# A change to a kernel

A Trainium2 kernel in Tile for eight cores. Each change is traced through the code before it is run; then its result is given, and at the end why.

## The reference

~~~python
import jax, jax.numpy as jnp
from jax import lax
import numpy as np
D_MODEL = 2048
BATCH = 1
SEQ = 256
DEPTH = 2
PLE_DIM = 256
N_MIXERS = 2
RET_HEADS = 8
RET_QK_DIM = D_MODEL // RET_HEADS
RET_V_DIM = 2 * D_MODEL // RET_HEADS
RET_PROJ = 2 * RET_HEADS * RET_QK_DIM + 2 * RET_HEADS * RET_V_DIM
RET_CHUNK = 128
ROPE_BASE = 10000.0
POOL_WIDTH = 2 * D_MODEL
POOL_WINDOWS = (2, 4, 8, 16)
POOL_GROUPS = len(POOL_WINDOWS)
POOL_GROUP_DIM = POOL_WIDTH // POOL_GROUPS
N_RET_LAYERS = (DEPTH + 1) // 2
N_POOL_LAYERS = DEPTH // 2
NORM_EPS = 1e-6
GN_EPS = 1e-5
kernel_name = "retnet_pool_interleaved_hybrid"
def rms_norm(x, gain):
    x32 = x.astype(jnp.float32)
    y = x32 * lax.rsqrt(jnp.mean(x32 * x32, axis=-1, keepdims=True) + NORM_EPS)
    return (y * gain.astype(jnp.float32)).astype(x.dtype)
def rotate_pairs(x, cos, sin):
    xr = x.reshape(x.shape[:-1] + (x.shape[-1] // 2, 2))
    x0, x1 = xr[..., 0], xr[..., 1]
    out = jnp.stack([x0 * cos - x1 * sin, x1 * cos + x0 * sin], axis=-1)
    return out.reshape(x.shape)
def retention_branch(xn, w_in, w_out):
    b, s, _ = xn.shape
    h, dk, dv, c = RET_HEADS, RET_QK_DIM, RET_V_DIM, RET_CHUNK
    n = s // c
    f32 = jnp.float32
    q, k, v, g = jnp.split(xn @ w_in, [h * dk, 2 * h * dk, 2 * h * dk + h * dv], axis=-1)
    q = q.reshape(b, s, h, dk).astype(f32)
    k = k.reshape(b, s, h, dk).astype(f32)
    v = v.reshape(b, s, h, dv).astype(f32)
    pos = jnp.arange(s, dtype=f32)
    freq = ROPE_BASE ** (-jnp.linspace(0.0, 1.0, dk // 2, dtype=f32))
    ang = pos[:, None] * freq[None, :]
    cos = jnp.cos(ang)[None, :, None, :]
    sin = jnp.sin(ang)[None, :, None, :]
    q = rotate_pairs(q, cos, sin)
    k = rotate_pairs(k, cos, sin) * (dk ** -0.5)
    log_gamma = jnp.log1p(-(2.0 ** (-5.0 - jnp.arange(h, dtype=f32))))
    idx = jnp.arange(c, dtype=f32)
    diff = idx[:, None] - idx[None, :]
    inner_decay = jnp.where(diff[None] >= 0,
                            jnp.exp(jnp.maximum(diff, 0.0)[None] * log_gamma[:, None, None]),
                            0.0)
    q_decay = jnp.exp((idx + 1.0)[:, None] * log_gamma[None, :])
    k_decay = jnp.exp((c - 1.0 - idx)[:, None] * log_gamma[None, :])
    chunk_decay = jnp.exp(c * log_gamma)
    qc = q.reshape(b, n, c, h, dk)
    kc = k.reshape(b, n, c, h, dk)
    vc = v.reshape(b, n, c, h, dv)
    scores = jnp.einsum('bnihd,bnjhd->bnhij', qc, kc) * inner_decay
    y_inner = jnp.einsum('bnhij,bnjhv->bnihv', scores, vc)
    def step(state, inp):
        q_n, k_n, v_n = inp
        y = jnp.einsum('bihd,bhdv->bihv', q_n, state) * q_decay[None, :, :, None]
        state = state * chunk_decay[None, :, None, None] + jnp.einsum(
            'bjhd,bjhv->bhdv', k_n * k_decay[None, :, :, None], v_n)
        return state, y
    state0 = jnp.zeros((b, h, dk, dv), f32)
    _, y_cross = lax.scan(step, state0, (jnp.moveaxis(qc, 1, 0), jnp.moveaxis(kc, 1, 0),
                                         jnp.moveaxis(vc, 1, 0)))
    y = (y_inner + jnp.moveaxis(y_cross, 0, 1)).reshape(b, s, h, dv)
    mu = jnp.mean(y, axis=-1, keepdims=True)
    var = jnp.mean(jnp.square(y - mu), axis=-1, keepdims=True)
    y = ((y - mu) * lax.rsqrt(var + GN_EPS)).reshape(b, s, h * dv).astype(xn.dtype)
    return (jax.nn.silu(g) * y) @ w_out
def pool_branch(xn, w_in, w_group, scale, w_out):
    b, s, _ = xn.shape
    u, g = jnp.split(xn @ w_in, 2, axis=-1)
    u32 = u.astype(jnp.float32)
    csum = jnp.cumsum(u32, axis=1)
    t = jnp.arange(s)
    outs = []
    for gi, w in enumerate(POOL_WINDOWS):
        lo, hi = gi * POOL_GROUP_DIM, (gi + 1) * POOL_GROUP_DIM
        c_g = csum[..., lo:hi]
        c_lag = jnp.pad(c_g, ((0, 0), (w, 0), (0, 0)))[:, :s]
        cnt = jnp.minimum(t + 1, w).astype(jnp.float32)[None, :, None]
        outs.append((c_g - c_lag) / cnt - u32[..., lo:hi])
    d = jnp.stack(outs, axis=2).astype(xn.dtype)
    mixed = jnp.einsum('bsgc,gce->bsge', d, w_group).reshape(b, s, POOL_WIDTH) * scale
    return (mixed * jax.nn.silu(g)) @ w_out
def setup_float32(seed: int = 0) -> dict:
    key = jax.random.key(0)
    ks = jax.random.split(key, 16)
    nrm = jax.random.normal
    f32 = jnp.float32
    x = nrm(ks[0], (BATCH, SEQ, D_MODEL), f32)
    p = nrm(ks[1], (DEPTH, BATCH, SEQ, PLE_DIM), f32)
    ret_norm = 1.0 + 0.02 * nrm(ks[2], (N_RET_LAYERS, D_MODEL), f32)
    ret_w_in = nrm(ks[3], (N_RET_LAYERS, D_MODEL, RET_PROJ), f32) * D_MODEL ** -0.5
    ret_w_out = nrm(ks[4], (N_RET_LAYERS, RET_HEADS * RET_V_DIM, D_MODEL), f32) * (RET_HEADS * RET_V_DIM) ** -0.5
    pool_norm = 1.0 + 0.02 * nrm(ks[5], (N_POOL_LAYERS, D_MODEL), f32)
    pool_w_in = nrm(ks[6], (N_POOL_LAYERS, D_MODEL, 2 * POOL_WIDTH), f32) * D_MODEL ** -0.5
    pool_w_group = nrm(ks[7], (N_POOL_LAYERS, POOL_GROUPS, POOL_GROUP_DIM, POOL_GROUP_DIM), f32) * POOL_GROUP_DIM ** -0.5
    pool_scale = 1.0 + 0.1 * nrm(ks[8], (N_POOL_LAYERS, POOL_WIDTH), f32)
    pool_w_out = nrm(ks[9], (N_POOL_LAYERS, POOL_WIDTH, D_MODEL), f32) * POOL_WIDTH ** -0.5
    ple_norm = 1.0 + 0.02 * nrm(ks[10], (DEPTH, D_MODEL), f32)
    ple_w_gate = nrm(ks[11], (DEPTH, D_MODEL, D_MODEL), f32) * D_MODEL ** -0.5
    ple_w_proj = nrm(ks[12], (DEPTH, PLE_DIM, D_MODEL), f32) * PLE_DIM ** -0.5
    final_norm = 1.0 + 0.02 * nrm(ks[13], (D_MODEL,), f32)
    return {"x": x, "p": p, "ret_norm": ret_norm, "ret_w_in": ret_w_in, "ret_w_out": ret_w_out,
            "pool_norm": pool_norm, "pool_w_in": pool_w_in, "pool_w_group": pool_w_group,
            "pool_scale": pool_scale, "pool_w_out": pool_w_out, "ple_norm": ple_norm,
            "ple_w_gate": ple_w_gate, "ple_w_proj": ple_w_proj, "final_norm": final_norm}
def reference_float32(x, p, ret_norm, ret_w_in, ret_w_out, pool_norm, pool_w_in, pool_w_group,
              pool_scale, pool_w_out, ple_norm, ple_w_gate, ple_w_proj, final_norm):
    h = x
    for i in range(DEPTH):
        j = i // N_MIXERS
        if i % N_MIXERS == 0:
            h = h + retention_branch(rms_norm(h, ret_norm[j]), ret_w_in[j], ret_w_out[j])
        else:
            h = h + pool_branch(rms_norm(h, pool_norm[j]), pool_w_in[j], pool_w_group[j],
                                pool_scale[j], pool_w_out[j])
        gate = jax.nn.sigmoid(rms_norm(h, ple_norm[i]) @ ple_w_gate[i])
        h = h + gate * (p[i] @ ple_w_proj[i])
    return rms_norm(h, final_norm)
_drawn_inputs = setup_float32
def setup_float32(seed=0):
    import zlib
    import numpy as np
    out = dict(_drawn_inputs(seed))
    spreads = {}
    factors = {'ret_norm': 2.847, 'pool_norm': 5.36, 'ple_norm': 50.847, 'final_norm': 7.686}
    for name, (base, spread) in spreads.items():
        noise = np.random.default_rng([zlib.crc32(name.encode()), seed]).standard_normal(out[name].shape)
        drawn = base * np.exp(spread * noise) if base else spread * noise
        out[name] = __import__('jax').numpy.asarray(drawn.astype(out[name].dtype))
    for name, factor in factors.items():
        out[name] = (out[name] * factor).astype(out[name].dtype)
    return out
def setup_inputs():
    return {k: jnp.asarray(v).astype(jnp.bfloat16) for k, v in setup_float32(0).items()}
def reference(**inputs):
    out = reference_float32(**{k: v.astype(jnp.float32) for k, v in inputs.items()})
    return jax.tree.map(lambda v: v.astype(jnp.bfloat16), out)
~~~

## The kernel

This version passes the check below.

~~~python
import numpy as np
import ml_dtypes
import concourse.bass as bass
import concourse.tile as tile
from concourse import mybir
from concourse.libnrt import ArmIdentity
from concourse.replica_groups import get_dma_mask_from_physical
BF = mybir.dt.bfloat16
F32 = mybir.dt.float32
ALU = mybir.AluOpType
ACTF = mybir.ActivationFunctionType
P = 128
D = 2048
S = 256
DK = 256
DV = 512
HEADS = 8
NEPS = 1e-6
GEPS = 1e-5
WINDOWS = (2, 4, 8, 16)
DEPTH = 4
ALL8 = ("core_a", "core_b", "hbm")
GROUPS = [list(range(8))]
ARMS = [ArmIdentity(i, n=128) for i in range(128)]
LOG = {a.logical: i for i, a in enumerate(ARMS)}
PAS = {a.logical: a.pa for a in ARMS}
def input_shard_spec():
    return {
        "ret_w_out": (None, None, ALL8),
        "pool_norm": (None, ALL8),
        "pool_w_group": (None, ("core_a", "core_b"), None, "hbm"),
        "pool_scale": (None, ALL8),
        "pool_w_out": (None, None, ALL8),
        "ple_norm": (None, ALL8),
        "ple_w_gate": (None, None, ALL8),
        "ple_w_proj": (None, None, ALL8),
        "final_norm": (ALL8,),
    }
def _rope_tables():
    freq = 10000.0 ** (-np.linspace(0.0, 1.0, DK // 2, dtype=np.float32))
    ang = freq.astype(np.float32)[:, None] * np.arange(S, dtype=np.float32)[None, :]
    cs = np.stack([np.cos(ang.astype(np.float64)), np.sin(ang.astype(np.float64))], axis=1)
    return np.ascontiguousarray(cs.astype(ml_dtypes.bfloat16))
def _core_tables():
    lg = np.log1p(-(2.0 ** (-5.0 - np.arange(HEADS, dtype=np.float64))))
    s = np.arange(P)[:, None]
    t = np.arange(P)[None, :]
    d0 = (t - s).astype(np.float64)
    out = np.zeros((HEADS, P, 416), np.float64)
    for r in range(HEADS):
        w = WINDOWS[r // 2]
        inside = (s <= t) & (s > t - w)
        eye = np.eye(P)
        out[r, :, 0:128] = np.where(d0 >= 0, np.exp(np.maximum(d0, 0) * lg[r]), 0.0) * DK ** -0.5
        out[r, :, 128:256] = np.exp((d0 + P) * lg[r]) * DK ** -0.5
        out[r, :, 256:384] = inside / w - eye
        out[r, :, 384:400] = (inside / np.minimum(t + 1, w) - eye)[:, 0:16]
        out[r, :, 400:416] = ((s > t + P - w) / w)[:, 0:16]
    return np.ascontiguousarray(out.astype(ml_dtypes.bfloat16))
class Stream:
    def __init__(self):
        self.now = 0.0
        self.jobs = []
        self.n = 0
    def later(self, delay, fn):
        self.n += 1
        self.jobs.append((self.now + delay, self.n, fn))
        self.jobs.sort()
    def step(self, ns):
        self.now += ns
        while self.jobs and self.jobs[0][0] <= self.now:
            self.jobs.pop(0)[2]()
    def flush(self):
        while self.jobs:
            t, _, fn = self.jobs.pop(0)
            self.now = max(self.now, t)
            fn()
def kernel(tc, ins, outs):
    nc = tc.nc
    out = outs[0]
    rope_c = nc.inline_tensor(_rope_tables(), name="rope_c")
    core_c = nc.inline_tensor(_core_tables(), name="core_c")
    ET = mybir.EngineType
    with (
        tc.sbuf_pool(name="sb", bufs=1) as sb,
        tc.psum_pool(name="ps", bufs=1) as ps,
        tc.manual_schedule(engines={ET.PE, ET.SP, ET.Activation, ET.DVE, ET.Pool}),
    ):
        def T(shape, dt=BF, name=None, tag=None, bufs=1):
            return sb.tile(shape, dt, name=name, tag=tag or name, bufs=bufs)
        mmn = [0]
        def mmps(shape):
            mmn[0] += 1
            return ps.tile(shape, F32, name=f"mm{mmn[0]}", tag="mm", bufs=5)
        def tpps(shape):
            mmn[0] += 1
            return ps.tile(shape, BF, name=f"tp{mmn[0]}", tag="tp", bufs=3)
        st = Stream()
        def mm(o, l, r, start, stop):
            nc.tensor.matmul(o, l, r, start=start, stop=stop)
            st.step(r.free_size() / 1.95 if hasattr(r, "free_size") else 130)
        zr = [[T([P, 8, 256], name=f"zr{h}{e}") for e in range(2)] for h in range(2)]
        hr = [[[T([P, 8, 65], F32, name=f"hr{x}{h}{c}") for c in range(2)] for h in range(2)] for x in range(2)]
        hr += hr
        z2r = zr
        dr = [T([P, 512], name=f"dr{h}") for h in range(2)]
        shared = [t[:] for a in zr for t in a]
        shared += [t[:] for x in hr[:2] for a in x for t in a] + [t[:] for t in dr]
        flight = []
        waiting = []
        SYNC = mybir.DependencyInfo(mybir.DependencyClass.Sync, mybir.DependencyReason.DATA)
        def hold(event):
            waiting.append([event, None])
        def event(name, inst):
            for w in waiting:
                if w[0] == name:
                    tc.add_manual_dep(w[1].ins, inst.ins.name, SYNC, reason="exchange first")
        def ld(o, i, gated=True, eng=None):
            ins_ = (eng or nc.sync).dma_start(out=o, in_=i)
            if gated and len(flight) >= DEPTH:
                tc.add_manual_dep(ins_.ins, flight[-DEPTH].ins.name, SYNC, reason="queue depth")
            for w in waiting:
                if w[1] is None:
                    w[1] = ins_
            if gated is not None:
                flight.append(ins_)
        xx = T([P, 2, 4096], name="xx")
        xs = xx[:, 0, :].rearrange("p (h d) -> p h d", h=2)
        xT = xx[:, 1, :].rearrange("p (j s) -> p j s", s=S)
        xv = ins["x"][0].rearrange("(h p) d -> p h d", p=P)
        wz = T([P, 512], name="wz")
        nc.vector.memset(wz[:], 0.0)
        onesq = T([P, P], name="onesq")
        nc.vector.memset(onesq[:], 1.0)
        mhalf = T([P, 1], F32, name="mhalf")
        nc.vector.memset(mhalf[:], -0.5)
        ident = T([P, P], name="ident")
        nc.gpsimd.affine_select(out=ident[:], in_=onesq[:], pattern=[[-1, P]], compare_op=ALU.is_equal,
                                fill=0.0, base=0, channel_multiplier=1)
        def ldx(c0, c1):
            ld(xs[:, :, c0 * 128:c1 * 128], xv[:, :, c0 * 128:c1 * 128], False)
        ldx(0, 4)
        gst = T([16, P], name="gst")
        ld(gst[:], ins["ret_norm"][0].rearrange("(j p) -> j p", p=P), False)
        ldx(4, 8)
        pid = nc.sync.partition_id()
        hb = pid % 2
        pidp = nc.gpsimd.partition_id()
        pida = nc.scalar.partition_id()
        wq = T([P, 16, 256], name="wq")
        wk = T([P, 16, 256], name="wk")
        wv = T([P, 16, 512], name="wv")
        wg = T([P, 16, 512], name="wg")
        win = ins["ret_w_in"][0].rearrange("(j p) c -> p j c", p=P)
        def ldqk(j0, j1, eng, me, gated):
            js = slice(j0, j1)
            ld(wq[:, js, :], win[:, js, bass.ds(me * 256, 256)], gated, eng)
            ld(wk[:, js, :], win[:, js, bass.ds(me * 256 + 2048, 256)], gated, eng)
        ldqk(0, 2, nc.scalar, pida, False)
        ldqk(2, 4, nc.scalar, pida, False)
        for j0, j1 in ((4, 6), (6, 8), (8, 12), (12, 16)):
            if j0 >= 8:
                ldx(j0, j1)
            ldqk(j0, j1, nc.sync, pid, False)
        rope = T([P, 2, S], name="rope")
        ld(rope[:], rope_c[:, :, :])
        gst2 = T([10, P], name="gst2")
        fgr = T([1, 256], name="fgr")
        small = [(gst2[0:2, :], ins["pool_norm"][0].rearrange("(j p) -> j p", p=P)),
                 (gst2[2:6, :], ins["ple_norm"].rearrange("i (j p) -> (i j) p", p=P)),
                 (gst2[6:10, :], ins["pool_scale"][0].rearrange("(j p) -> j p", p=P)),
                 (fgr[:], ins["final_norm"][:].rearrange("(o c) -> o c", o=1))]
        def ld512(w, src, off, n=16):
            for q in range(n // 2):
                js = slice(q * 2, q * 2 + 2)
                ld(w[:, js, :], src[:, js, bass.ds(off, 512)])
                if q >= 2 and small:
                    ld(*small.pop(0), None, nc.gpsimd)
        def ldwo(w, src, ev):
            sv = src.rearrange("(r e i p) c -> e i p r c", e=2, i=2, p=P)
            for e in range(2):
                for i in range(2):
                    for q in range(2):
                        if (e, i, q) in ev:
                            hold(ev[e, i, q])
                        ld(w[:, e, i * 8 + q * 4:i * 8 + q * 4 + 4, :], sv[e, i, :, q * 4:q * 4 + 4])
        def ldgt(w, src, k, ev=None):
            sv = src.rearrange("(r k p) c -> k p r c", k=2, p=P)
            for q in range(2):
                if q == 1 and ev:
                    hold(ev)
                ld(w[:, k, q * 4:q * 4 + 4, :], sv[k, :, q * 4:q * 4 + 4, :])
        ld512(wv, win, pid * 512 + 4096)
        tab = T([P, 416], name="tab")
        ld(tab[:], core_c[:, :, :][bass.ds(pid, 1)].rearrange("o p f -> p (o f)"))
        decay = tab[:, 0:256].rearrange("p (t i) -> p t i", t=2)
        poolm = [tab[:, 256:384], T([P, P], name="poolm"), tab[:, 400:416]]
        nc.gpsimd.tensor_copy(poolm[1][:, 16:128], tab[:, 272:384])
        nc.gpsimd.tensor_copy(poolm[1][:, 0:16], tab[:, 384:400])
        ld512(wg, win, pid * 512 + 8192)
        wo = T([P, 2, 16, 256], name="wo")
        ldwo(wo, ins["ret_w_out"][0], {(1, 1, 0): "z00"})
        xo = T([P, 2, 256], name="xo")
        nc.gpsimd.tensor_copy(xo[:], xs[:, :, bass.ds(pidp * 256, 256)])
        wgt = [T([P, 2, 8, 256], name="wgt0"), None]
        pl = T([P, 2, 2, 256], name="pl")
        wpr = T([P, 2, 2, 256], name="wpr")
        def ldpl(i):
            ld(pl[:, i], ins["p"][i, 0].rearrange("(h p) c -> p h c", p=P), None)
            ld(wpr[:, i], ins["ple_w_proj"][i].rearrange("(j p) c -> p j c", p=P), None)
        hold("z01")
        ldgt(wgt[0], ins["ple_w_gate"][0], 0)
        ldpl(0)
        hold("z11")
        ldgt(wgt[0], ins["ple_w_gate"][0], 1)
        wpu = wpg = wgr = wo2 = None
        with tc.collective(replica_groups=GROUPS, shared_outs=shared, sems=21) as cc:
            semi = [0]
            joint = {}
            def bcast(dst, src, pair=None):
                if pair in joint:
                    sem, inc0, dst0 = joint.pop(pair)
                else:
                    sem, inc0, dst0 = cc.sems[semi[0]], 0, []
                    semi[0] += 1
                inc = cc.remote_dma_broadcast_einops(dst, src, remote_sem=sem, repeat="R p f -> S p R f")
                if pair is not None and not dst0:
                    joint[pair] = (sem, inc, [dst])
                else:
                    cc.wait_inc(sem, inc0 + inc, acquire=dst0 + [dst])
            def pairx(dst, src):
                sem = cc.sems[semi[0]]
                semi[0] += 1
                for arm in tc.SwitchCoreId([mybir.EngineType.Pool], n=128):
                    to = PAS[arm.logical ^ 1]
                    mask = get_dma_mask_from_physical(LOG[arm.logical], LOG[arm.logical ^ 1])
                    cc.remote_dma(dst, src, remote_sem=sem, pid=to.pnc, routing_id=to.rid, dma_engine_mask=mask)
                cc.wait_inc(sem, bin(mask).count("1"), acquire=[dst])
            def rms(ss, name):
                r = T([P, 1], F32, name=name)
                nc.gpsimd.tensor_tensor(r[:], ss, mhalf[:], ALU.pow)
                return r
            wps = mmps([P, 512])
            for i in range(6):
                mm(wps[:], wz[:, 0:128], wz[:], True, True)
            gain = T([P, 32], F32, name="gain")
            gps = tpps([P, 16])
            nc.tensor.transpose(gps[:], gst[:], ident[0:16, 0:16])
            nc.vector.tensor_copy(gain[:, 0:16], gps[:])
            g_pool = [gain[:, 16 + c:17 + c] for c in range(2)]
            g_ple = [[gain[:, 18 + 2 * i + c:19 + 2 * i + c] for c in range(2)] for i in range(2)]
            fgn = T([P, 256], F32, name="fgn")
            def late_gains():
                gp2 = tpps([P, 10])
                nc.tensor.transpose(gp2[:], gst2[:], ident[0:10, 0:10])
                nc.vector.tensor_copy(gain[:, 16:26], gp2[:])
                fps = mmps([P, 256])
                nc.tensor.matmul(fps[:], onesq[0:1, :], fgr[:], start=True, stop=True)
                nc.scalar.copy(fgn[:], fps[:])
            def xtrans(q):
                tp = tpps([P, 2, S])
                for jj in range(2):
                    j = q * 2 + jj
                    for h in range(2):
                        nc.tensor.transpose(tp[:, jj, h * 128:(h + 1) * 128], xs[:, h, j * 128:(j + 1) * 128], ident[:])
                for jj in range(2):
                    j = q * 2 + jj
                    if q % 2 == 0:
                        nc.vector.tensor_scalar(xT[:, j, :], tp[:, jj, :], gain[:, j:j + 1], None, ALU.mult)
                    else:
                        nc.scalar.activation(xT[:, j, :], tp[:, jj, :], ACTF.Copy, scale=gain[:, j:j + 1])
            qps = mmps([P, 2, S])
            kps = mmps([P, 2, S])
            def qk(q):
                for j in range(q * 2, q * 2 + 2):
                    for w, pt in ((wq, qps), (wk, kps)):
                        wt = w[:, j, :].rearrange("p (m t) -> p t m", t=2)
                        for e in range(2):
                            nc.tensor.matmul(pt[:, e, :], wt[:, e, :], xT[:, j, :], start=(j == 0 and e == 0), stop=(j == 15 and e == 1), skip_group_check=True)
                            st.step(131)
            junk = T([P, 512], name="junk")
            ssx = [T([P, 4], F32, name=f"ssx{h}") for h in range(2)]
            def squares(q):
                for h in range(2):
                    nc.scalar.activation(junk[:], xs[:, h, q * 512:(q + 1) * 512], ACTF.Square, scale=D ** -0.5, accum_out=ssx[h][:, q:q + 1])
            xtrans(0)
            xtrans(1)
            for q in range(8):
                qk(q)
                if q < 6:
                    xtrans(q + 2)
                if q in (1, 3, 5, 7):
                    squares(q // 2)
            rot = []
            for nm, pt in (("q", qps), ("k", kps)):
                a = T([P, 2, S], F32, name="rota", tag="t2k", bufs=3)
                b = T([P, 2, S], F32, name="rotb", tag="t2k", bufs=3)
                o = T([P, 2, S], name=f"rot{nm}")
                nc.vector.tensor_tensor(a[:], pt[:], rope[:, 0:1, :].to_broadcast([P, 2, S]), ALU.mult)
                nc.vector.tensor_tensor(b[:], pt[:], rope[:, 1:2, :].to_broadcast([P, 2, S]), ALU.mult)
                nc.vector.tensor_tensor(o[:, 0, :], a[:, 0, :], b[:, 1, :], ALU.subtract)
                nc.vector.tensor_tensor(o[:, 1, :], a[:, 1, :], b[:, 0, :], ALU.add)
                rot.append(o)
            qr, kr = rot
            rx = []
            for h in range(2):
                s1 = T([P, 1], F32, name=f"s1x{h}")
                jx = T([P, 2], F32, name=f"jx{h}")
                nc.vector.scalar_tensor_tensor(jx[:], ssx[h][:, 0:2], NEPS / 2, ssx[h][:, 2:4], ALU.add, ALU.add, accum_out=s1[:])
                rx.append(rms(s1[:], f"rx{h}"))
            vt = []
            def vproj():
                pv = [mmps([P, 512]) for h in range(2)]
                for j in range(16):
                    for h in range(2):
                        mm(pv[h][:], xT[:, j, h * 128:(h + 1) * 128], wv[:, j, :], j == 0, j == 15)
                for h in range(2):
                    v = T([P, 512], name=f"v{h}")
                    nc.scalar.activation(v[:], pv[h][:], ACTF.Copy, scale=rx[h][:])
                    vt.append(v)
            sct = {}
            def scores(h):
                p = mmps([P, h + 1, P])
                for jb in range(h + 1):
                    for e in range(2):
                        mm(p[:, jb, :], kr[:, e, jb * 128:(jb + 1) * 128], qr[:, e, h * 128:(h + 1) * 128], e == 0, e == 1)
                for jb in range(h + 1):
                    t = T([P, P], name=f"sc{h}{jb}")
                    nc.vector.scalar_tensor_tensor(t[:], p[:, jb, :], rx[jb][:], decay[:, h - jb, :], ALU.mult, ALU.mult)
                    sct[h, jb] = t
            yn = {}
            norms = {}
            powers = {}
            def yproj(h):
                p = mmps([P, 512])
                for jb in range(h + 1):
                    mm(p[:], sct[h, jb][:], vt[jb][:], jb == 0, jb == h)
                stt = T([P, 6], F32, name=f"bst{h}")
                nc.vector.bn_stats(stt[:], p[:])
                mv = T([P, 2], F32, name=f"mv{h}")
                nc.vector.bn_aggr(mv[:], stt[:])
                r2 = T([P, 1], F32, name=f"r2{h}")
                nc.vector.tensor_tensor(r2[:], rx[h][:], rx[h][:], ALU.mult)
                vv = T([P, 1], F32, name=f"vv{h}")
                nc.vector.tensor_scalar(vv[:], mv[:, 1:2], r2[:], GEPS, ALU.mult, ALU.add)
                powers[h] = lambda: nc.gpsimd.tensor_tensor(vv[:], vv[:], mhalf[:], ALU.pow)
                if h == 0:
                    powers[h]()
                y = T([P, 512], name=f"yn{h}")
                yn[h] = y
                def norm(e):
                    es = slice(e * 256, e * 256 + 256)
                    if e == 0:
                        nc.vector.tensor_tensor(vv[:], vv[:], rx[h][:], ALU.mult)
                    nc.vector.tensor_scalar(y[:, es], p[:, es], mv[:, 0:1], vv[:], ALU.subtract, ALU.mult)
                norms[h] = norm
            zt = {}
            def gsilu(h, e, p, r, dst):
                es = slice(e * 256, e * 256 + 256)
                sg = T([P, 256], F32, name="sg", tag="t2k", bufs=3)
                nc.scalar.activation(sg[:], p[:], ACTF.Sigmoid, scale=r[:])
                nc.vector.scalar_tensor_tensor(dst[:, es], p[:], r[:], sg[:], ALU.mult, ALU.mult)
            def sendz(src, e, dst, nm, col=None):
                zp = T([P, 256], name=nm)
                tp = tpps([P, 256])
                for i in range(2):
                    nc.tensor.transpose(tp[:, i * 128:(i + 1) * 128], src[:, (2 * e + i) * 128:(2 * e + i + 1) * 128], ident[:])
                for i in range(2) if col is not None else range(1):
                    cs = slice(i * 128, i * 128 + 128) if col is not None else slice(0, 256)
                    sc_ = gain[:, col + 2 * e + i:col + 2 * e + i + 1] if col is not None else 1.0
                    if e == 0 and col is not None:
                        last = nc.vector.tensor_scalar(zp[:, cs], tp[:, cs], sc_, None, ALU.mult)
                    else:
                        last = nc.scalar.activation(zp[:, cs], tp[:, cs], ACTF.Copy, scale=sc_)
                event(nm.replace("zp", "z") if col is None else nm, last)
                bcast(dst[:], zp[:])
            def gproj(h):
                G = T([P, 512], name=f"Ga{h}", tag=f"G{h}")
                z = T([P, 512], name=f"z{h}")
                for e in range(2):
                    es = slice(e * 256, e * 256 + 256)
                    p = mmps([P, 256])
                    for j in range(16):
                        mm(p[:], xT[:, j, h * 128:(h + 1) * 128], wg[:, j, es], j == 0, j == 15)
                    gsilu(h, e, p, rx[h], G)
                    nc.vector.tensor_tensor(z[:, es], yn[h][:, es], G[:, es], ALU.mult)
                    st.later(2300 if h + e == 0 else 1600, lambda e=e: sendz(z, e, zr[h][e], f"zp{h}{e}"))
            def late_loads():
                nonlocal wpu, wpg, wgr, wo2
                wpu = T([P, 16, 512], name="wpu", tag="xx")
                wpg = T([P, 16, 512], name="wpg", tag="wg")
                pin = ins["pool_w_in"][0].rearrange("(r k p) c -> k p r c", k=2, p=P)
                for q in range(8):
                    ev = {0: "h001", 2: "h011", 4: "h100", 6: "h101"}.get(q)
                    if ev:
                        hold(ev)
                    k, r = q // 4, (q % 4) * 2
                    ld(wpu[:, 2 * q:2 * q + 2, :], pin[k][:, r:r + 2, bass.ds(pid * 512, 512)])
                wgr = T([P, 8, 512], name="wgr", tag="wk")
                wgv = ins["pool_w_group"][0, 0]
                for q in range(4):
                    off = hb * 512 + q * 256 if q < 2 else 512 - hb * 512 + (q - 2) * 256
                    ld(wgr[:, 2 * q:2 * q + 2, :], wgv[bass.ds(off, 256), :].rearrange("(j p) c -> p j c", p=P))
                for e in range(2):
                    for q in range(4):
                        k, r = q // 2, (q % 2) * 4
                        ld(wpg[:, 4 * q:4 * q + 4, e * 256:e * 256 + 256], pin[k][:, r:r + 4, bass.ds(pid * 512 + 4096 + e * 256, 256)])
                wo2 = T([P, 2, 16, 256], name="wo2", tag="wv")
                ldwo(wo2, ins["pool_w_out"][0], {(0, 1, 1): "z2p00", (1, 1, 0): "z2p01"})
                wgt[1] = T([P, 2, 8, 256], name="wgt1", tag="wq")
                hold("z2p10")
                ldpl(1)
                hold("z2p11")
                ldgt(wgt[1], ins["ple_w_gate"][1], 0)
                ldgt(wgt[1], ins["ple_w_gate"][1], 1, "h201")
            st.later(5500, lambda: scores(0))
            st.later(5500, lambda: scores(1))
            st.later(7000, late_gains)
            vproj()
            st.later(900, lambda: yproj(0))
            st.later(1400, lambda: norms[0](0))
            st.later(3100, lambda: norms[0](1))
            st.later(3300, lambda: yproj(1))
            st.later(5300, lambda: powers[1]())
            st.later(5900, lambda: norms[1](0))
            st.later(6000, lambda: norms[1](1))
            gproj(0)
            gproj(1)
            late_loads()
            pp = {}
            pT = {}
            def pp_t(i):
                for h in range(2):
                    tp = tpps([P, 256])
                    for c in range(2):
                        nc.tensor.transpose(tp[:, c * 128:(c + 1) * 128], pl[:, i, h, c * 128:(c + 1) * 128], ident[:])
                        st.step(66)
                    pT[i, h] = T([P, 256], name=f"pT{i}{h}")
                    nc.scalar.copy(pT[i, h][:], tp[:])
            def pp_m(i):
                for h in range(2):
                    pm = mmps([P, 256])
                    for c in range(2):
                        mm(pm[:], pT[i, h][:, c * 128:(c + 1) * 128], wpr[:, i, c, :], c == 0, c == 1)
                    t = T([P, 256], F32, name=f"pp{i}{h}")
                    nc.scalar.copy(t[:], pm[:])
                    pp[i, h] = t
            hcur = {}
            for h in range(2):
                hcur[h] = xo[:, h, :]
            def finish(x, h, c, hb_, gcol, wait):
                pay = T([P, 65], F32, name=f"pay{x}{h}{c}")
                jk = T([P, 128], name="jk", bufs=2)
                nc.scalar.activation(jk[:], hb_[:], ACTF.Square, scale=D ** -0.5, accum_out=pay[:, 64:65])
                def go():
                    tp = tpps([P, 128])
                    event(f"h{x}{h}{c}", nc.tensor.transpose(tp[:], hb_[:], ident[:]))
                    nc.vector.tensor_scalar(pay[:, 0:64].bitcast(BF), tp[:], gcol, None, ALU.mult)
                    bcast(hr[x][h][c][:], pay[:], (x, h) if x + h != 1 else None)
                st.later(wait, go)
            def outproj(x, h, zz, w, gcols):
                hn = T([P, 256], F32, name=f"h{x}{h}")
                pc = [mmps([P, 128]) for c in range(2)]
                for e in range(2):
                    for c in range(2):
                        cs = slice(c * 128, c * 128 + 128)
                        for i in range(2):
                            for r in range(8):
                                mm(pc[c][:], zz[h][e][:, r, i * 128:(i + 1) * 128], w[:, e, i * 8 + r, cs],
                                   e == 0 and r == 0 and i == 0, e == 1 and r == 7 and i == 1)
                        if e == 1:
                            hb_ = T([P, 128], name=f"hb{x}{h}{c}")
                            nc.vector.tensor_tensor(hb_[:], pc[c][:], hcur[h][:, cs], ALU.add)
                            finish(x, h, c, hb_, gcols[c], 700)
                            nc.vector.tensor_tensor(hn[:, cs], pc[c][:], hcur[h][:, cs], ALU.add)
                hcur[h] = hn[:]
            def rstd_of(x, h):
                a = hr[x][h][0][:, :, 64:65]
                b = hr[x][h][1][:, :, 64:65]
                j8 = T([P, 8, 1], F32, name=f"j8{x}{h}")
                s1 = T([P, 1], F32, name=f"sr{x}{h}")
                nc.vector.scalar_tensor_tensor(j8[:], a, NEPS / 8, b, ALU.add, ALU.add, accum_out=s1[:])
                return rms(s1[:], f"rr{x}{h}")
            rst = {}
            last = []
            def gate(i, h, x, xn, gcols):
                hn = T([P, 256], F32, name=f"hg{x}{h}")
                old = hcur[h]
                cs = [slice(c * 128, c * 128 + 128) for c in range(2)]
                pcs = {}
                def part(c, k):
                    if k == 0:
                        pcs[c] = mmps([P, 128])
                    for rr in range(8):
                        mm(pcs[c][:], hr[x][h][k][:, rr, 0:64].bitcast(BF), wgt[i][:, k, rr, cs[c]], k == 0 and rr == 0, k == 1 and rr == 7)
                def half(c):
                    pc = pcs[c]
                    if h == 0 and c == 0:
                        rst[x, 0] = rstd_of(x, 0)
                    sg = T([P, 128], F32, name="sgg", bufs=4)
                    hb_ = T([P, 128], name=f"hbg{x}{h}{c}") if xn is not None else None
                    res = hn[:, cs[c]] if xn is None else hb_[:]
                    pay = T([P, 65], F32, name=f"pay{'f' if xn is None else xn}{h}{c}")
                    jk = T([P, 128], name="jk", bufs=2)
                    nc.scalar.activation(sg[:], pc[:], ACTF.Sigmoid, scale=rst[x, h][:])
                    def close():
                        nc.scalar.activation(jk[:], res, ACTF.Square, scale=D ** -0.5, accum_out=pay[:, 64:65])
                        if xn is None:
                            bcast(hr[3][h][c][:], pay[:], (3, h))
                    def mul():
                        nc.vector.tensor_tensor(sg[:], sg[:], pp[i, h][:, cs[c]], ALU.mult)
                    def add():
                        nc.vector.tensor_tensor(res, sg[:], old[:, cs[c]], ALU.add)
                        if h == 0 and c == 0:
                            rst[x, 1] = rstd_of(x, 1)
                    def put():
                        nc.vector.tensor_tensor(pay[:, 0:64].bitcast(BF), res, fgn[:, cs[c]], ALU.mult)
                    def go():
                        tp = tpps([P, 128])
                        event(f"h{xn}{h}{c}", nc.tensor.transpose(tp[:], hb_[:], ident[:]))
                        nc.vector.tensor_scalar(pay[:, 0:64].bitcast(BF), tp[:], gcols[c], None, ALU.mult)
                        bcast(hr[xn][h][c][:], pay[:])
                    def keep():
                        nc.vector.tensor_tensor(hn[:, cs[c]], sg[:], old[:, cs[c]], ALU.add)
                    if xn is not None:
                        st.later(300, lambda: (mul(), add()))
                        st.later(900, close)
                        st.later(1350, go)
                        st.later(2900, keep)
                    else:
                        while last:
                            last.pop(0)()
                        mul()
                        add()
                        put()
                        last.append(close)
                        if h + c == 2:
                            last.pop()()
                    if xn is None and h + c == 2:
                        nc.scalar.activation(junk[:, 0:1], onesq[:, 0:1], ACTF.Sqrt)
                if i == 1 and h == 0:
                    part(0, 0)
                    part(1, 0)
                    part(0, 1)
                    half(0)
                    part(1, 1)
                    half(1)
                else:
                    for c in range(2):
                        part(c, 0)
                        part(c, 1)
                        half(c)
                hcur[h] = hn[:]
            outproj(0, 0, zr, wo, g_ple[0])
            pp_t(0)
            outproj(0, 1, zr, wo, g_ple[0])
            pp_m(0)
            gate(0, 0, 0, 1, g_pool)
            gate(0, 1, 0, 1, g_pool)
            ub = {}
            G2 = {}
            rb = {}
            dT = {}
            rp = {}
            def uproj(h):
                p = mmps([P, 512])
                n = 0
                for k in range(2):
                    for r in range(8):
                        mm(p[:], hr[1][h][k][:, r, 0:64].bitcast(BF), wpu[:, 8 * k + r, :], n == 0, n == 15)
                        n += 1
                rp[h] = rstd_of(1, h)
                u = T([P, 512], name=f"u{h}", tag=f"yn{h}")
                nc.scalar.activation(u[:], p[:], ACTF.Copy, scale=rp[h][:])
                ub[h] = u
                def pool():
                    q = mmps([P, 4, P])
                    for ct in range(4):
                        cs = slice(ct * 128, ct * 128 + 128)
                        if h == 0:
                            mm(q[:, ct, :], ub[0][:, cs], poolm[1][:], True, True)
                        else:
                            nc.tensor.matmul(q[:, ct, :], ub[1][:, cs], poolm[0], start=True, stop=False, skip_group_check=True)
                            nc.tensor.matmul(q[:, ct, 0:16], ub[0][:, cs], poolm[2], start=False, stop=True, skip_group_check=True)
                            st.step(100)
                    d = T([P, 512], name=f"dT{h}", tag=f"v{h}")
                    nc.vector.tensor_copy(d[:], q[:].rearrange("p a b -> p (a b)"))
                    dT[h] = d
                    pairx(dr[h][:], d[:])
                st.later(900, pool)
                dg = [T([P, P], name=f"dg{h}{k}") for k in range(2)]
                nc.vector.tensor_scalar(dg[0][:], ident[:], rp[h][:], None, ALU.mult)
                nc.vector.scalar_tensor_tensor(dg[1][:], ident[:], rp[h][:], dg[0][:], ALU.mult, ALU.subtract)
                def spread():
                    q = mmps([P, P])
                    for k in range(2):
                        mm(q[:], onesq[:], dg[k][:], k == 0, k == 1)
                    rb[h] = T([P, 1, P], F32, name=f"rb{h}")
                    nc.scalar.copy(rb[h][:], q[:].rearrange("p (o s) -> p o s", o=1))
                st.later(2600, spread)
            def g2proj(h, e):
                p = mmps([P, 2, P])
                for i in range(2):
                    cs = slice((2 * e + i) * 128, (2 * e + i) * 128 + 128)
                    n = 0
                    for k in range(2):
                        for r in range(8):
                            mm(p[:, i, :], wpg[:, 8 * k + r, cs], hr[1][h][k][:, r, 0:64].bitcast(BF), n == 0, n == 15)
                            n += 1
                t = T([P, 2, P], F32, name="gt", bufs=3)
                sg = T([P, 2, P], F32, name="gs", bufs=3)
                nc.vector.tensor_tensor(t[:], p[:], rb[h][:].to_broadcast([P, 2, P]), ALU.mult)
                nc.scalar.activation(sg[:], t[:], ACTF.Sigmoid)
                G2[h, e] = (t, sg)
            mixed = {}
            def mix_mm(h, e):
                pm = mmps([P, 2, P])
                for i in range(2):
                    cs = slice((2 * e + i) * 128, (2 * e + i) * 128 + 128)
                    for kt in range(8):
                        src = (dT[h] if kt < 4 else dr[h])
                        mm(pm[:, i, :], wgr[:, kt, cs], src[:, (kt % 4) * 128:(kt % 4) * 128 + 128], kt == 0, kt == 7)
                mx = T([P, 2, P], F32, name=f"mx{h}{e}")
                for i in range(2):
                    nc.scalar.activation(mx[:, i, :], pm[:, i, :], ACTF.Copy, scale=gain[:, 22 + 2 * e + i:23 + 2 * e + i])
                mixed[h, e] = mx
            def mix_out(h, e):
                t, sg = G2[h, e]
                zp = T([P, 2, P], name=f"z2p{h}{e}")
                nc.vector.tensor_tensor(t[:], t[:], sg[:], ALU.mult)
                event(f"z2p{h}{e}", nc.vector.tensor_tensor(zp[:], t[:], mixed[h, e][:], ALU.mult))
                bcast(z2r[h][e][:], zp[:].rearrange("p i s -> p (i s)"))
            uproj(0)
            uproj(1)
            mix_mm(0, 0)
            mix_mm(0, 1)
            g2proj(0, 0)
            mix_out(0, 0)
            g2proj(1, 0)
            g2proj(0, 1)
            mix_out(0, 1)
            g2proj(1, 1)
            for e in range(2):
                mix_mm(1, e)
                mix_out(1, e)
            outproj(2, 0, z2r, wo2, g_ple[1])
            pp_t(1)
            outproj(2, 1, z2r, wo2, g_ple[1])
            pp_m(1)
            gate(1, 0, 2, None, None)
            gate(1, 1, 2, None, None)
            st.flush()
        ofa = T([P, 2, 2048], name="ofa", tag="wgt0")
        ofs = [ofa[:, h, :].rearrange("p (r c f) -> p r c f", r=8, c=2) for h in range(2)]
        rf = [T([P, 1], F32, name=f"rf{h}") for h in range(2)]
        def ssum(h):
            a = hr[3][h][0][:, :, 64:65]
            b = hr[3][h][1][:, :, 64:65]
            j8 = T([P, 8, 1], F32, name=f"j8f{h}")
            s1 = T([P, 1], F32, name=f"srf{h}")
            nc.vector.scalar_tensor_tensor(j8[:], a, NEPS / 8, b, ALU.add, ALU.add, accum_out=s1[:])
            return s1
        def sc(h, c, r0, r1, eng=None):
            dst, src = ofs[h][:, r0:r1, c, :], hr[3][h][c][:, r0:r1, 0:64].bitcast(BF)
            if eng is nc.scalar:
                nc.scalar.activation(dst, src, ACTF.Copy, scale=rf[h][:])
            else:
                nc.vector.tensor_scalar(dst, src, rf[h][:], None, ALU.mult)
        def put(h, r0, r1):
            nc.sync.dma_start(out=out[0, h * 128:(h + 1) * 128, r0 * 256:r1 * 256], in_=ofa[:, h, r0 * 256:r1 * 256])
        nc.gpsimd.tensor_tensor(rf[0][:], ssum(0)[:], mhalf[:], ALU.pow)
        sc(0, 1, 5, 8, nc.scalar)
        for r0, r1 in ((0, 2), (2, 5)):
            sc(0, 0, r0, r1)
            sc(0, 1, r0, r1)
            put(0, r0, r1)
        nc.scalar.activation(rf[1][:], ssum(1)[:], ACTF.Sqrt)
        sc(0, 0, 5, 8)
        put(0, 5, 8)
        nc.vector.reciprocal(rf[1][:], rf[1][:])
        for r0, r1 in ((0, 2), (2, 5), (5, 8)):
            sc(1, 0, r0, r1)
            sc(1, 1, r0, r1)
            put(1, r0, r1)
~~~

## The check

Each version is built for the chip and then run in the instruction-level simulator with its race detector on. The run must end, and the outputs must be finite and agree with the reference within bounds. A version can fail by a data race, a semaphore race, a deadlock, NaN or inf, wrong values, a read of memory that it has not written, or a refusal by the build. The simulator fills memory that was never written with NaN and refuses most reads of bytes that still belong to an earlier tile. Tile gives a tile its slot at its first write; tiles of one tag take their slots in the order in which the code first writes them, while other ready work may be reordered; a deadlock over slots is found when the kernel is built. The race detector takes semaphore waits and drains, with what follows from them, as order. Queue order serves between TensorE's matmuls and transposes, except in the row-tile case below; on another engine it does not order a compute instruction's write after an earlier compute instruction's read, whatever the distance. It also counts as data races, when nothing orders them, two engines on one PSUM bank and 32-partition quadrant, reads included; two matmuls from different row tiles of one tiling mode into one bank and quadrant; and two Pool instructions in which different Q7 cores both read or both write the same 16 partitions, the cores being counted from each operand's start partition. A wait on an engine's compute instruction covers its earlier compute instructions. Most reads of SBUF or PSUM bytes last written under another tensor's name are refused, padding included.

## Change 1, to the kernel above

~~~diff
--- before.py
+++ after.py
@@ -36,11 +36,11 @@
         "ple_w_proj": (None, None, ALL8),
         "final_norm": (ALL8,),
     }
-def _rope_tables():
-    freq = 10000.0 ** (-np.linspace(0.0, 1.0, DK // 2, dtype=np.float32))
-    ang = freq.astype(np.float32)[:, None] * np.arange(S, dtype=np.float32)[None, :]
-    cs = np.stack([np.cos(ang.astype(np.float64)), np.sin(ang.astype(np.float64))], axis=1)
-    return np.ascontiguousarray(cs.astype(ml_dtypes.bfloat16))
+def _rope_table():
+    freq = (10000.0 ** (-np.linspace(0.0, 1.0, DK // 2, dtype=np.float32))).astype(np.float32).astype(np.float64)[:, None]
+    step = np.arange(16, dtype=np.float64)[None, :]
+    c, f = freq * step * 16, freq * step
+    return np.concatenate([np.cos(c), np.sin(c), np.cos(f), np.sin(f)], axis=1).astype(np.float32)
 def _core_tables():
     lg = np.log1p(-(2.0 ** (-5.0 - np.arange(HEADS, dtype=np.float64))))
     s = np.arange(P)[:, None]
@@ -56,7 +56,9 @@
         out[r, :, 256:384] = inside / w - eye
         out[r, :, 384:400] = (inside / np.minimum(t + 1, w) - eye)[:, 0:16]
         out[r, :, 400:416] = ((s > t + P - w) / w)[:, 0:16]
-    return np.ascontiguousarray(out.astype(ml_dtypes.bfloat16))
+    words = np.ascontiguousarray(_rope_table()).view(ml_dtypes.bfloat16)
+    words = np.broadcast_to(words[None], (HEADS, P, 128))
+    return np.ascontiguousarray(np.concatenate([out.astype(ml_dtypes.bfloat16), words], axis=2))
 class Stream:
     def __init__(self):
         self.now = 0.0
@@ -78,7 +80,6 @@
 def kernel(tc, ins, outs):
     nc = tc.nc
     out = outs[0]
-    rope_c = nc.inline_tensor(_rope_tables(), name="rope_c")
     core_c = nc.inline_tensor(_core_tables(), name="core_c")
     ET = mybir.EngineType
     with (
@@ -162,8 +163,28 @@
             if j0 >= 8:
                 ldx(j0, j1)
             ldqk(j0, j1, nc.sync, pid, False)
-        rope = T([P, 2, S], name="rope")
-        ld(rope[:], rope_c[:, :, :])
+            if j0 == 8:
+                tab = T([P, 544], name="tab")
+                ld(tab[:], core_c[:, :, :][bass.ds(pid, 1)].rearrange("o p f -> p (o f)"), False)
+        decay = tab[:, 0:256].rearrange("p (t i) -> p t i", t=2)
+        poolm = [tab[:, 256:384], T([P, P], name="poolm"), tab[:, 400:416]]
+        nc.gpsimd.tensor_copy(poolm[1][:, 16:128], tab[:, 272:384])
+        nc.gpsimd.tensor_copy(poolm[1][:, 0:16], tab[:, 384:400])
+        rt = tab[:, 416:544].bitcast(F32)
+        rope = T([P, 2, S], F32, name="rope")
+        rtmp = T([P, S], F32, name="rtmp")
+        def steps(k, coarse):
+            v = rt[:, k * 16:k * 16 + 16]
+            v = v.rearrange("p (a o) -> p a o", o=1) if coarse else v.rearrange("p (o b) -> p o b", o=1)
+            return v.to_broadcast([P, 16, 16])
+        def rope_fill():
+            tv = rtmp[:].rearrange("p (a b) -> p a b", a=16)
+            for t, (k0, k1, op) in enumerate(((0, 1, ALU.subtract), (1, 0, ALU.add))):
+                rv = rope[:, t, :].rearrange("p (a b) -> p a b", a=16)
+                nc.gpsimd.tensor_tensor(rv, steps(k0, True), steps(2, False), ALU.mult)
+                nc.gpsimd.tensor_tensor(tv, steps(k1, True), steps(3, False), ALU.mult)
+                nc.gpsimd.tensor_tensor(rv, rv, tv, op)
+        rope_fill()
         gst2 = T([10, P], name="gst2")
         fgr = T([1, 256], name="fgr")
         small = [(gst2[0:2, :], ins["pool_norm"][0].rearrange("(j p) -> j p", p=P)),
@@ -191,12 +212,6 @@
                     hold(ev)
                 ld(w[:, k, q * 4:q * 4 + 4, :], sv[k, :, q * 4:q * 4 + 4, :])
         ld512(wv, win, pid * 512 + 4096)
-        tab = T([P, 416], name="tab")
-        ld(tab[:], core_c[:, :, :][bass.ds(pid, 1)].rearrange("o p f -> p (o f)"))
-        decay = tab[:, 0:256].rearrange("p (t i) -> p t i", t=2)
-        poolm = [tab[:, 256:384], T([P, P], name="poolm"), tab[:, 400:416]]
-        nc.gpsimd.tensor_copy(poolm[1][:, 16:128], tab[:, 272:384])
-        nc.gpsimd.tensor_copy(poolm[1][:, 0:16], tab[:, 384:400])
         ld512(wg, win, pid * 512 + 8192)
         wo = T([P, 2, 16, 256], name="wo")
         ldwo(wo, ins["ret_w_out"][0], {(1, 1, 0): "z00"})
~~~

### Trace

1. The hunks in order.
   - `_rope_tables` (bf16, [128, 2, 256]) becomes `_rope_table`, float32 [128, 64]: cos and sin of the coarse angle, then cos and sin of the fine angle, 16 columns each.
   - `_core_tables` appends those words, viewed as bf16, to each core's rows: 416 + 128 = 544 columns.
   - The inline tensor `rope_c` goes.
   - The `rope` load goes. `tab` becomes [128, 544], loaded inside the loop at `j0 == 8` with `gated=False`. `decay`, `poolm` and the two Pool copies move up. `rope` becomes F32, `rtmp` is new, and six Pool `tensor_tensor` instructions fill `rope`.
   - The old `tab` block after `ld512(wv, ...)` goes.

2. Table values. `freq` is [128, 1], `step` is [1, 16], so `c` and `f` are [128, 16]; the concatenation is [128, 64], float32 and contiguous. The view as a 2-byte type gives [128, 128], broadcast to (8, 128, 128). Concatenating with (8, 128, 416) on axis 2 gives (8, 128, 544). Both parts have the ml_dtypes bfloat16 dtype, so concatenation moves bytes without conversion. Some of those halves may be NaN patterns when read as bf16; is that an input NaN? The DMA source and destination are both bf16, so it is a plain copy, and Pool reads them only through `bitcast(F32)`. The float32 values are finite cosines and sines. Low halves of fp32 words are carried as bits.

3. Bitcast alignment. `tab[:, 416:544]` starts at byte 832 of a row; 832 / 4 = 208, a whole word, and the row is 1088 bytes = 272 words. The Trainium skill's SBUF page asks for a start at a multiple of the element size, and pool slots are padded to at least 32 bytes. `rt` is [128, 64] F32. The kernel already bitcasts a column slice, `pay[:, 0:64].bitcast(BF)`, in the other direction; here the sliced last dim of 128 halves to 64 exactly.

4. Angle identity. For position s = 16a + b, cos(C+F) = cosC·cosF − sinC·sinF and sin(C+F) = sinC·cosF + cosC·sinF. First trip t=0: k0=0, k1=1, subtract: `rv = steps(0)*steps(2)` is cosC·cosF, `tv = steps(1)*steps(3)` is sinC·sinF, then the difference. Last trip t=1: k0=1, k1=0: sinC·cosF plus cosC·sinF. At s=17, a=1, b=1: C = 16·freq, F = freq, sum 17·freq. At s=255, a=15, b=15: 240+15. `rope[:, t, :]` split as (a b), a=16, puts s at 16a+b. The first table index is cos and the second sin, as before.
   The old table multiplied in float32; the new one uses the float32 `freq` in float64. The largest difference is around 1e-5 radian, below the old bf16 rounding.

5. Broadcast shapes. `v` is [128, 16]; `"p (a o) -> p a o", o=1` gives [128, 16, 1], broadcast on the last dim to [128, 16, 16], step 0. The fine one gives [128, 1, 16], broadcast on the middle. Are step-0 operands legal on Pool? The operand encoding is step/count pairs in free dims; partition dim stays one row per step. Old code used `rope[:, 0:1, :].to_broadcast([P, 2, S])` on the Vector engine in the middle dim; the last-dim form is another step of 0 in the same kind of pair. All Pool operands are SBUF, fp32, three dims. `tensor_tensor` with mult, subtract and add is ordinary elementwise work there.

6. Pool instruction order. Each Pool operand begins at partition 0 and covers 128, so core k works on 16k..16k+15 for every input and output; no two different cores touch one group. In-place `rv = rv op tv` reads and writes the same element with the same pattern. On trip 1 `tv` is written after trip 0's third instruction read it: a write after an earlier read on one engine, which queue order does not cover for the detector. Who orders it? Tile tracks RAW, WAR and WAW through tile access history and emits the waits; `manual_schedule` fixes order while the printed code elsewhere relies on those tracked dependencies, e.g. `vv` raised in place by `nc.gpsimd.tensor_tensor(vv[:], vv[:], mhalf[:], ALU.pow)` after Vector writes. The access goes through plain `rtmp[:]` views, so tracking sees it.

7. `tab` scope and load. The loop values are j0 = 4, 6, 8, 12, so `j0 == 8` is met once, and `tab` is bound before `decay` is taken. `core_c[...][bass.ds(pid, 1)]` uses `pid` of the sync engine, and `ld` with `eng=None` issues on `nc.sync`: matching. `pid` is defined above the loop. `gated=False` is not `None`, so the instruction is appended to `flight`.

8. `flight` count. Before: `rope` load was gated by default and appended; `tab` was gated and appended after the eight `wv` loads. After: `tab` is appended among the ungated ones and one entry is missing. Gating uses `flight[-4]`, so the first `wv` load now waits on the entry four back: the sequence ends x(8), q, k, tab, x(12), q, k; four back is `tab`... counted: last four are tab? Entries at the end are [k(8), tab, x(12), q(12), k(12)], so `flight[-4]` is `tab`. All are earlier on the sync queue, hence no cycle. `hold` has filled nothing yet: `waiting` is empty until `ldwo`, so no event dependency attaches to a different load.

9. Does a `hold` later attach differently? The order of loads from `ld512(wg, ...)` onward is unchanged, and `small.pop` goes by q only. Loads of `small` use `gated=None` and add nothing to `flight`.

10. Pool order before other Pool work. The Pool queue now has `poolm` copies and six fills ahead of the gpsimd DMA issues and `xo`. The copies wait on `tab`, a sync DMA behind ungated loads; that DMA waits on nothing from Pool. `ident` was issued earlier on Pool. No wait loops back. Before, the `poolm` copies stood behind the two `wv`-time small loads; moving them ahead only delays those issues.

11. Rope use. `nc.vector.tensor_tensor(a[:], pt[:], rope[:, 0:1, :]..., ALU.mult)`: one PSUM input, fp32 PSUM with fp32 SBUF, F32 output. Every column of `rope` is written: 2 × 256. `rotq`/`rotk` stay bf16, since `T` defaults to BF there.

12. Space. `rope` grows from 1024 to 2048 bytes, `rtmp` adds 1024, `tab` grows from 832 to 1088: about 2304 bytes per partition. Old total in bytes, by tag:
   - zr 4×4096 = 16384; hr 8×2080 = 16640; dr 2048; xx 16384; wz 1024; wq 8192, wk 8192, wv 16384, wg 16384; wo 16384; wgt0 8192; pl, wpr 2048 each. Sum 130304.
   - onesq, ident, poolm 256 each; xo 1024; gst, gst2 256 each, fgr 512; fgn 1024; junk 1024; t2k 3×2048 = 6144; rot 2048; v, yn, G, z 2048 each; sc 768; zp and z2p 4096; pT 2048; pp 4096; jk 512; sgg 2048; hb and hbg 2048; pay 12×260, padded 288, 3456; hn h and hg 8×1024 = 8192; dg 1024; rb 1024; gt, gs 6144; mx 4096; small stats about 2000. Sum near 62500.
   The total, with the tables, is about 195 KB against about 208 KiB, leaving well over 5 KiB.

13. Weighing. The riskiest new access is trip 1's overwrite of `rtmp` after trip 0's read on Pool, closed by Tile's dependency tracking over the plain views. The in-place `rv` update closes on reading and writing the same element with the same pattern and on Tile's dependency tracking, and the fp32 words inside a bf16 table close on the word-aligned offset 832. Numerics improve slightly. No fault is found; a pass is forecast, with a residual doubt over the builder's treatment of the bitcast or of the broadcast operands on Pool.

Verdict before the run: it passes the check (chance of passing: 85 in 100).

### Result

The version produced NaN or inf.

~~~text
concourse.bass_interp.WorkerFailure: Worker process crashed during simulation: 1 (exit code 1), 2 (exit code 1), 3 (exit code 1), 4 (exit code 1), 5 (exit code 1), 6 (exit code 1), 7 (exit code 1), 8 (exit code 1)
Worker 1 raised bass_rust.NonfiniteError: core_c has 409 nan elements, 0.5873736213235294%
(The other workers' errors are in this exception's `raised`, and on stderr.)
~~~

## Trying a fix

The message counts 409 NaN elements in `core_c`; 409 over 0.5873736% is 69632 = 128 * 544, one core's slice, so the values are judged in the table's own dtype when `ld(tab[:], ...)` reads it. Step 2 raised NaN patterns and dismissed them because the copy is plain. `_rope_table()` viewed as bf16 makes every low half an element. A cosine just under 1, such as 0x3F7FFFFF, has low half 0xFFFF, a bf16 NaN; slow frequencies give many. The `words` view set this off. The repair must keep the bits but name them in a dtype in which all are finite. Viewed as float32, a pair of bf16 values takes its exponent from its finite high half, and the rope words are cosines and sines. So table and `tab` become float32, and the bf16 parts are bitcast.

~~~diff
--- before.py
+++ after.py
@@ -59,5 +59,5 @@
     words = np.ascontiguousarray(_rope_table()).view(ml_dtypes.bfloat16)
     words = np.broadcast_to(words[None], (HEADS, P, 128))
-    return np.ascontiguousarray(np.concatenate([out.astype(ml_dtypes.bfloat16), words], axis=2))
+    return np.ascontiguousarray(np.concatenate([out.astype(ml_dtypes.bfloat16), words], axis=2)).view(np.float32)
 class Stream:
     def __init__(self):
@@ -165,11 +165,12 @@
             ldqk(j0, j1, nc.sync, pid, False)
             if j0 == 8:
-                tab = T([P, 544], name="tab")
+                tab = T([P, 272], F32, name="tab")
                 ld(tab[:], core_c[:, :, :][bass.ds(pid, 1)].rearrange("o p f -> p (o f)"), False)
-        decay = tab[:, 0:256].rearrange("p (t i) -> p t i", t=2)
-        poolm = [tab[:, 256:384], T([P, P], name="poolm"), tab[:, 400:416]]
-        nc.gpsimd.tensor_copy(poolm[1][:, 16:128], tab[:, 272:384])
-        nc.gpsimd.tensor_copy(poolm[1][:, 0:16], tab[:, 384:400])
-        rt = tab[:, 416:544].bitcast(F32)
+        tb = tab[:, 0:208].bitcast(BF)
+        decay = tb[:, 0:256].rearrange("p (t i) -> p t i", t=2)
+        poolm = [tb[:, 256:384], T([P, P], name="poolm"), tb[:, 400:416]]
+        nc.gpsimd.tensor_copy(poolm[1][:, 16:128], tb[:, 272:384])
+        nc.gpsimd.tensor_copy(poolm[1][:, 0:16], tb[:, 384:400])
+        rt = tab[:, 208:272]
         rope = T([P, 2, S], F32, name="rope")
         rtmp = T([P, S], F32, name="rtmp")
~~~

Every float32 element of `core_c` is finite, and `tb` covers only the 416 finite bf16 columns, so no access names a NaN. The row stays 1088 bytes, so space is unchanged; 208 words are 416 halves, and `rt` keeps byte 832. Some bf16 pairs are float32 subnormals, which a plain copy should keep, as with the packed `pay` words. The remaining doubt is the Pool fills with broadcast operands, or a race that the stopped run did not reach. Chance of passing: 88 in 100.

The patched version passed the check.

The run confirms that the float32 naming removes the NaN report and that the Pool fills with broadcast operands pass; it was not run on a chip. No cosine was counted, so "slow frequencies give many" stays unproven. The patch only quiets the check: the same 1088 bytes per row move and the same arithmetic follows. It gives up no overlap and no part of the change, and no other printed table needs mending.

## Why change 1 failed

Elements are tested in the dtype of the view through which each instruction or DMA reads them. The load reads `core_c` as bf16, without a bitcast, and the later `bitcast(F32)` governs only Pool's own reads; the percentage, whose base is the slice's bf16 elements, agrees. Before the change `_rope_tables` rounded each cosine and sine to bf16, so every element was a finite number.

On a chip only the checker objects: a copy between equal dtypes moves the bytes, and Pool reads them as float32.

The trace in hindsight. Step 2 reached the place and closed it wrongly. It asked about NaN patterns and answered that both sides are bf16, "so it is a plain copy", assuming that a copy is not inspected. The stated check lists NaN or inf as a failure of its own, and the bf16 view through which the load reads `core_c` was in print. Working one value would have warned: the cosine of 1e-4 times step 3 is about 4.5e-8 below 1.0, which rounds to 0x3F7FFFFF. Step 13 then closed the fp32 words by the offset 832, which answers alignment only.

Step 10 is also miscounted: `if q >= 2 and small` pops all four small loads during the `wv` loads, not two. Step 12 lists 12 `pay` tiles, where x = 0, 1, 2 and `f` give 16, and `hb` with `hbg` make 3072 bytes, not 2048; the space verdict stands.

To carry over. When float32 words are packed into a bf16 constant table and a load or an instruction reads them through a bf16 view, test the low halves as bf16 numbers under a checker that rejects NaN or inf, although a same-dtype copy only moves bytes. Any low half whose eight exponent bits are all ones is one of them; cosines less than 128 float32 steps below 1.0 end in NaN halves from 0xFF81 to 0xFFFF.
